# A change to a kernel

A Trainium2 kernel in Tile. Each change is traced through the code before it is run; then its result is given, and at the end why.

## The inputs

From the reference program:

~~~python
D_MODEL = 1024
BATCH = 1
SEQ = 256
DEPTH = 2
GRID_W = 64
CTX_LEN = 256
EPS = 1e-6
MLSTM_HEADS = 8
MLSTM_DQK = 64
MLSTM_DV = 64
MLSTM_CONV = 3
MLSTM_CHUNK = 64
DIFF_HEADS = 4
DIFF_DQK = 64
DIFF_DV = 128
ROPE_BASE = 10000.0
Q_BLOCK = 128
CONV_WIDTH = 31
D_FF = 2816
N_EXPERTS = 8
TOP_K = 2
D_FF_EXPERT = 2816
MOE_BLOCK = 128
MQK = MLSTM_HEADS * MLSTM_DQK
MV = MLSTM_HEADS * MLSTM_DV
MG = 4 * MLSTM_HEADS
DQK = DIFF_HEADS * 2 * DIFF_DQK
DVW = DIFF_HEADS * DIFF_DV
OFF_MQ = 0
OFF_MK = OFF_MQ + MQK
OFF_MV = OFF_MK + MQK
OFF_MO = OFF_MV + MV
OFF_MG = OFF_MO + MV
OFF_DQ = OFF_MG + MG
OFF_DK = OFF_DQ + DQK
OFF_DV = OFF_DK + DQK
IN0_WIDTH = OFF_DV + DVW
MIX0_WIDTH = MV + DVW
kernel_name = 'hybrid_mlstm_diffattn_conformer_moe_dit'
F32 = jnp.float32
~~~

The reference program's inputs, by name, type and shape:

~~~text
x: float32 [1, 256, 1024]
c: float32 [1, 1024]
ctx: float32 [1, 256, 1024]
c_ctx: float32 [1024]
l0_mod_w: float32 [1024, 6144]
l0_mod_b: float32 [6144]
l0_mix_pre_g: float32 [1024]
l0_mix_post_g: float32 [1024]
l0_w_in: float32 [1024, 3616]
l0_mlstm_gate_b: float32 [32]
l0_mlstm_conv_w: float32 [3, 1024]
l0_mlstm_norm_g: float32 [512]
l0_lambda_q1: float32 [64]
l0_lambda_k1: float32 [64]
l0_lambda_q2: float32 [64]
l0_lambda_k2: float32 [64]
l0_diff_norm_g: float32 [512]
l0_w_out: float32 [1024, 1024]
l0_ffn_pre_g: float32 [1024]
l0_ffn_post_g: float32 [1024]
l0_ffn_w1: float32 [1024, 2816]
l0_ffn_w3: float32 [1024, 2816]
l0_ffn_w2: float32 [2816, 1024]
l1_mod_w: float32 [1024, 6144]
l1_mod_b: float32 [6144]
l1_mix_pre_g: float32 [1024]
l1_mix_post_g: float32 [1024]
l1_conv_pw1_w: float32 [1024, 2048]
l1_conv_pw1_b: float32 [2048]
l1_conv_dw_w: float32 [31, 1024]
l1_conv_dw_b: float32 [1024]
l1_conv_ln_g: float32 [1024]
l1_conv_ln_b: float32 [1024]
l1_conv_pw2_w: float32 [1024, 1024]
l1_conv_pw2_b: float32 [1024]
l1_ffn_pre_g: float32 [1024]
l1_ffn_post_g: float32 [1024]
l1_router_w: float32 [1024, 8]
l1_moe_w1: float32 [8, 1024, 2816]
l1_moe_w3: float32 [8, 1024, 2816]
l1_moe_w2: float32 [8, 2816, 1024]
~~~

## The kernel

This version passes the check below. Parts that the changes do not touch are left out, as marked.

~~~python
import math
from contextlib import ExitStack
import numpy as np
import concourse.bass as bass
import concourse.tile as tile
from concourse import mybir
from concourse._compat import with_exitstack
F32 = mybir.dt.float32
F32R = mybir.dt.float32r
I32 = mybir.dt.int32
U32 = mybir.dt.uint32
AF = mybir.ActivationFunctionType
ALU = mybir.AluOpType
AX = mybir.AxisListType
P = 128
D = 1024
KT = D // P
T = 256
TT = T // P
S = 512
DFF = 2816
NE = 8
EPS = 1e-6
NEG = -1.0e30
LAM_INIT = 0.8 - 0.6 * math.exp(-0.3 * 0)
UW = 2048
HW = T + 32
NV = 2
# ... lines 29 to 45 left out
CST, CST_W = _const_layout()
CST_A = CST["cos"][0]
CST_B = CST["mask"][0]
def _constants():
    c = np.zeros((P, CST_W), np.float32)
    def put(n, a):
        o, w = CST[n]
        c[: a.shape[0], o : o + w] = a
# ... lines 54 to 59 left out
    inv = (f32(10000.0) ** (-np.arange(0, 32, 2, dtype=f32) / f32(32))).astype(f32)
# ... lines 61 to 87 left out
COL, COL_W = _col_layout()
def _columns(i):
    c = np.zeros((P, COL_W), np.float32)
    def put(n, a):
        o, w = COL[n]
        c[: a.shape[0], o : o + w] = a
    def v(a):
        a = np.asarray(a).reshape(-1)
        return a.reshape(-1, P).T
# ... lines 97 to 122 left out
    def add(key, a):
        idx[key] = len(us)
        us.append(np.asarray(a).reshape(P, -1))
    def wst(w, c0):
        return w[:, c0 : c0 + 256].reshape(KT, P, 2, P).transpose(1, 2, 0, 3)
    def wst8(w, c0):
        return w[:, c0 : c0 + 256].reshape(KT, P, 256).transpose(1, 0, 2)
    def tst(w, k0, c0, n=512):
        nk = UW // n
        return w[k0 * P : (k0 + nk) * P, c0 : c0 + n].reshape(nk, P, n).transpose(1, 0, 2)
# ... lines 133 to 183 left out
def build(ctx: ExitStack, tc: tile.TileContext, d, unit, dbg=None):
    nc = tc.nc
    dbg = dbg or (lambda *a: None)
    sb = ctx.enter_context(tc.tile_pool(name="sb", bufs=1))
    ps = ctx.enter_context(tc.tile_pool(name="ps", bufs=4, space=bass.MemoryType.PSUM))
    ctr = [0]
    def nm(s):
        ctr[0] += 1
        return f"{s}_{ctr[0]}"
# ... lines 193 to 195 left out
    RING = {"raw": 4, "whi": 4, "wlo": 4}
    pos_ = {"raw": 0, "whi": 0, "wlo": 0}
    def tl(shape, tag, dt=F32, bufs=1):
        pool = sb
        for n, tags in (("l0", L0), ("l1", L1)):
            if tag in tags:
                pool, bufs = pools[n], tags[tag]
        return pool.tile(shape, dt, tag=tag, name=nm(tag), bufs=RING.get(tag, bufs))
    HW_ = UW // 2
    def ring(tag, dt=F32, w=UW):
        n2 = L1[tag + "2"] if "l1" in pools else 0
        q = pos_[tag] % (RING[tag] + n2)
        pos_[tag] += 1
        return tl([P, w], tag if q < RING[tag] else tag + "2", dt)
    def open_pool(n):
        pools[n] = tc.tile_pool(name=n, bufs=1)
        guard = pools[n]
        pools[n] = guard.__enter__()
        return guard
    def pm(tag="mm"):
        return ps.tile([P, 512], F32, tag=tag, name=nm(tag))
    V, A, G, PE = nc.vector, nc.scalar, nc.gpsimd, nc.tensor
    def mm(out, lhsT, rhs, start, stop):
        PE.matmul(out, lhsT, rhs, start=start, stop=stop)
    def f(ap):
        return ap.bitcast(F32)
    guard = open_pool("l0")
    xt = tl([P, TT, D], "x")
# ... lines 224 to 233 left out
    def late_loads():
        nc.sync.dma_start(cst2, d["cst"][:, CST_A:CST_B])
        nc.sync.dma_start(mask0, d["cst"][:, CST_B:])
    def K(n, a=0, b=None):
        o, w = CST[n]
        src, o = (cst, o) if o < CST_A else (cst2, o - CST_A)
        return src[:, o + a : o + (w if b is None else b)]
    def C(n, a=0, b=None):
        o, w = COL[n]
        return col[:, o + a : o + (w if b is None else b)]
    ident = K("ident")
# ... lines 245 to 249 left out
    room = []
    def raw(key, src=None):
        src = d["w"][unit[key]] if src is None else src
        tag = room.pop(0) if room else "raw"
        if tag == "xn":
            t = [tl([P, HW_], tag, bufs=2) for _ in range(2)]
            for q in range(2):
                nc.sync.dma_start(t[q], src[:, HW_ * q : HW_ * q + HW_])
            return t
        t = ring("raw") if tag == "raw" else tl([P, UW], tag)
        nc.sync.dma_start(t, src)
        return t[:, :HW_], t[:, HW_:]
    pre = {}
    def split(key, tag=None):
        if key in pre:
            return pre.pop(key)
        return halves(raw(key), tag)
    def ready(*keys):
        for k in keys:
            pre[k] = split(k)
    def half(r, q, room=None):
        cq = slice(HW_ * q, HW_ * q + HW_)
        rq = r[q]
        if room is None:
            hi = ring("whi", F32R, HW_)
            lo = ring("wlo", F32R, HW_)
        else:
            hi, lo = (t[:, cq] for t in room)
        A.copy(hi, rq)
        V.tensor_tensor(lo, rq, f(hi), ALU.subtract)
        return hi, lo
    def halves(r, tag=None):
        room = None if tag is None else [tl([P, UW], tag, F32R) for _ in range(2)]
        return [half(r, q, room) for q in range(2)]
    class Ahead:
        def __init__(self, keys):
            self.todo = [(k, q) for k in keys for q in range(2)]
            self.have = {}
        def step(self, n=1):
            for k, q in self.todo[:n]:
                if (k, q) in self.have:
                    continue
                if q == 0:
                    self.r = raw(k)
                self.have[k, q] = half(self.r, q)
            del self.todo[:n]
        def get(self, k, q):
            while (k, q) not in self.have:
                self.step()
            return self.have.pop((k, q))
    def by_k(half, n):
        return [t.rearrange("p (k c) -> p k c", k=n) for t in half]
    def hilo(src, hi, lo):
        A.copy(hi, src)
        V.tensor_tensor(lo, src, f(hi), ALU.subtract)
# ... lines 305 to 307 left out
    def modulation_input():
        A.activation(sct, C("c", 0, 16), AF.Tanh, scale=0.5)
        V.tensor_scalar(sct, sct, 1.0, 0.5, ALU.add, ALU.mult)
        V.tensor_tensor(sc, sct, C("c", 0, 16), ALU.mult)
        V.tensor_copy(scb[:, :, 0:16], sc[:, 0:8].unsqueeze(2).to_broadcast([P, KT, 16]))
        V.tensor_copy(scb[:, :, 16:32], sc[:, 8:16].unsqueeze(2).to_broadcast([P, KT, 16]))
    modc = [tl([P, 48], "modc0"), tl([P, 48], "modc1")]
    ugain = tl([P, 2, KT], "ugain")
    ushift = tl([P, 2, KT], "ushift")
    def mod_finish(l, g, pr, bank="aux"):
        rt = tl([P, 512], "cv", bufs=2)
        A.copy(rt, pr)
        pt = pm(bank)
        for b in range(4):
            PE.transpose(pt[:, P * b : P * b + P], rt[:, P * b : P * b + P], ident)
        v = pt.rearrange("p (b c i) -> p b c i", b=4, c=4)
        w = slice(16 * g, 16 * g + 16)
        mb = C("modb%d" % l)[:, w].rearrange("p (c b) -> p b c", b=4)
        V.tensor_tensor(modc[l][:, w].rearrange("p (c b) -> p b c", b=4), v[:, :, :, 0], mb, ALU.add)
    def mod_first(k, r):
        pr = pm("aux")
        for q in range(2):
            for c in range(4):
                kk = 2 * c + q
                mm(pr[32 * c : 32 * c + 32, :T], scb[:, kk, :], r[c // 2][:, T * (kk % 4) : T * (kk % 4) + T], q == 0, q == 1)
        rt = tl([P, T], "v32", bufs=2)
        A.copy(rt, pr[:, :T])
        return k, rt
    def mod_second(k, rt):
        pt = pm("aux")
        for s in range(2):
            mm(pt[:, 2 * s : 2 * s + 2], rt[:, P * s : P * s + P], K("msel"), True, True)
        b = C("modb0")
        V.tensor_scalar(ushift[:, :, k], pt[:, 0:2], b[:, k : k + 1], None, ALU.add)
        V.tensor_scalar(ugain[:, :, k], pt[:, 2:4], b[:, 8 + k : 9 + k], 1.0, ALU.add, ALU.add)
        V.tensor_scalar(ugain[:, :, k], ugain[:, :, k], C("g00", k, k + 1), None, ALU.mult)
    def mod_steps(l, g):
        pr = pm("mm")
        for k in range(KT):
            r = raw(("mod", l, g, k))
            for c in range(4):
                mm(pr[32 * c : 32 * c + 32, :], scb[:, k, :], r[c // 2][:, 512 * (c % 2) : 512 * (c % 2) + 512], k == 0, k == KT - 1)
            if k < KT - 1:
                yield
        mod_finish(l, g, pr)
        yield
    def mod_steps_v(l, g):
        acc = [tl([P, UW // 2], "xn", bufs=2) for _ in range(2)]
# ... lines 356 to 371 left out
    def fill(n=1000):
        while background and n > 0:
            if next(background[0], 0) == 0:
                background.pop(0)
            else:
                n -= 1
    def gain(g, scale):
        t = tl([P, 8], nm("gain"))
        V.scalar_tensor_tensor(t, scale, 1.0, g, ALU.add, ALU.mult)
        return t
    def rowb(colv, tag="gp"):
        t = tl([P, D], tag)
        for h in range(2):
            p_ = pm("aux")
            for k in range(4):
                PE.transpose(p_[:, P * k : P * k + P], colv[:, 4 * h + k : 4 * h + k + 1].to_broadcast([P, P]), ident)
            A.copy(t[:, 512 * h : 512 * h + 512], p_)
        return t
    def split_k(t):
        return [t[:, k, :] for k in range(t.shape[1])]
    def rstd_tok(ss, n, width):
        m = tl([P, n], nm("ms"))
        V.tensor_scalar(m, ss, 1.0 / width, EPS, ALU.mult, ALU.add)
        r = tl([P, n], nm("rs"))
        G.tensor_tensor(r, m, mhalf[:, :n], ALU.pow)
        return r
    def normed(src, t):
        ss = tl([P, 3], nm("ss"))
        for c in range(2):
            jk = tl([P, 512], "cvt", mybir.dt.bfloat16, bufs=2)
            A.activation(jk, src[:, t, 512 * c : 512 * c + 512], AF.Square, accum_out=ss[:, c : c + 1])
        V.tensor_tensor(ss[:, 2:3], ss[:, 0:1], ss[:, 1:2], ALU.add)
        r = rstd_tok(ss[:, 2:3], 1, D)
        xs = tl([P, D], "xn", bufs=2)
        for c in range(2):
            cs = slice(512 * c, 512 * c + 512)
            V.tensor_scalar(xs[:, cs], src[:, t, cs], r, None, ALU.mult)
        return xs
    def turn(xs, evac):
        for kp in range(KT // 2):
            pt = pm("aux")
            for j in range(2):
                for t in range(TT):
                    kk = P * (2 * kp + j)
                    PE.transpose(pt[:, T * j + P * t : T * j + P * t + P], xs[t][:, kk : kk + P], ident)
            evac(kp, pt)
    def turn_norm(src, evac):
        turn([normed(src, t) for t in range(TT)], evac)
    def affine(kp, src, gcol, scol, hi2, lo2, keep=None):
        v = tl([P, 2, T], "cv", bufs=2) if keep is None else keep[:, 2 * kp : 2 * kp + 2, :]
        for j in range(2):
            k = 2 * kp + j
            A.activation(v[:, j], src[:, j], AF.Identity, bias=scol[:, k : k + 1], scale=gcol[:, k : k + 1])
        V.tensor_copy(hi2, v)
        V.tensor_tensor(lo2, v, f(hi2), ALU.subtract)
    def prenorm(src, gcol, scol, hi, lo, keep=None):
        def evac(kp, pt):
            k2 = slice(2 * kp, 2 * kp + 2)
            affine(kp, pt.rearrange("p (j t) -> p j t", j=2), gcol, scol, hi[:, k2], lo[:, k2], keep)
        turn_norm(src, evac)
    def postnorm(ys, gp):
        for t in range(TT):
            ss = tl([P, 3], nm("ss"))
            w = tl([P, D], "xn", bufs=2)
            for c in range(2):
                cs = slice(512 * c, 512 * c + 512)
                jk = tl([P, 512], "cvt", mybir.dt.bfloat16, bufs=2)
                A.activation(jk, ys[t][c], AF.Square, accum_out=ss[:, c : c + 1])
                V.tensor_tensor(w[:, cs], ys[t][c], gp[:, cs], ALU.mult)
            V.tensor_tensor(ss[:, 2:3], ss[:, 0:1], ss[:, 1:2], ALU.add)
            r = rstd_tok(ss[:, 2:3], 1, D)
            for c in range(2):
                cs = slice(512 * c, 512 * c + 512)
                V.scalar_tensor_tensor(xt[:, t, cs], w[:, cs], r, xt[:, t, cs], ALU.mult, ALU.add)
    def rms_part(src, o):
        jk = tl([P, 512], "cvt", mybir.dt.bfloat16, bufs=2)
        A.activation(jk, src, AF.Square, scale=D**-0.5, accum_out=o)
    def rms_inv(ss):
        m = tl([P, 1], nm("ms"))
        V.tensor_scalar(m, ss[:, 0:1], ss[:, 1:2], EPS, ALU.add, ALU.add)
        r = tl([P, 1], nm("rs"))
        G.tensor_tensor(r, m, mhalf[:, :1], ALU.pow)
        return r
    class Norms:
        def __init__(self, ys, gp):
            self.ys, self.gp = ys, gp
            self.w = [tl([P, D], "xn", bufs=2) for _ in range(TT)]
            self.sy, self.sx = ([tl([P, 2], nm("ss")) for _ in range(TT)] for _ in range(2))
        def part(self, src, o):
            jk = tl([P, 512], "cvt", mybir.dt.bfloat16, bufs=2)
            A.activation(jk, src, AF.Square, scale=D**-0.5, accum_out=o)
        def inv(self, ss):
            m = tl([P, 1], nm("ms"))
            V.tensor_scalar(m, ss[:, 0:1], ss[:, 1:2], EPS, ALU.add, ALU.add)
            r = tl([P, 1], nm("rs"))
            G.tensor_tensor(r, m, mhalf[:, :1], ALU.pow)
            return r
        def y(self, t, c):
            self.part(self.ys[t][c], self.sy[t][:, c : c + 1])
            cs = slice(512 * c, 512 * c + 512)
            V.tensor_tensor(self.w[t][:, cs], self.ys[t][c], self.gp[:, cs], ALU.mult)
        def x(self, t):
            r = self.inv(self.sy[t])
            for c in range(2):
                cs = slice(512 * c, 512 * c + 512)
                V.scalar_tensor_tensor(xt[:, t, cs], self.w[t][:, cs], r, xt[:, t, cs], ALU.mult, ALU.add)
                self.part(xt[:, t, cs], self.sx[t][:, c : c + 1])
        def over(self, t, r):
            xs = tl([P, D], "xn", bufs=2)
            V.tensor_scalar(xs[:, :512], xt[:, t, :512], r, None, ALU.mult)
            A.mul(xs[:, 512:], xt[:, t, 512:], r)
            return xs
    def turned(src):
        out = []
        for b in range(2):
            pt = pm("aux")
            for k in range(4):
                kk = P * (4 * b + k)
                PE.transpose(pt[:, P * k : P * k + P], src[:, kk : kk + P], ident)
            out.append(pt.rearrange("p (k t) -> p k t", k=4))
        return out
    def fence_after(*ins):
        fence = ExitStack()
        for i in ins:
            fence.enter_context(tc.issue_after(i.ins))
        return fence
    def boundary(ys, gp, evac, lo_part):
        N = Norms(ys, gp)
        N.y(0, 0)
        N.y(0, 1)
        N.x(0)
        r = N.inv(N.sx[0])
        N.y(1, 0)
        xs0 = N.over(0, r)
        N.y(1, 1)
        b0 = turned(xs0)
        e0 = evac(0, 0, b0[0])
        N.x(1)
        r = N.inv(N.sx[1])
        lo_part(0, 0, e0)
        e1 = evac(0, 1, b0[1])
        b1 = turned(N.over(1, r))
        e0 = evac(1, 0, b1[0])
        lo_part(1, 0, e0)
        e2 = evac(1, 1, b1[1])
        lo_part(0, 1, e1)
        return fence_after(*lo_part(1, 1, e2))
    def modulate(gcol, scol, hi, lo):
        def evac(t, b, pt):
            v = tl([P, 4, P], "cv", bufs=2)
            for j in range(4):
                k = 4 * b + j
                i = A.activation(v[:, j], pt[:, j], AF.Identity, bias=scol[:, k : k + 1], scale=gcol[:, k : k + 1])
            return v, i
        def lo_part(t, b, v):
            for h in range(2):
                o = (slice(None), slice(4 * b + 2 * h, 4 * b + 2 * h + 2), slice(P * t, P * t + P))
                vh = v[0][:, 2 * h : 2 * h + 2]
                V.tensor_copy(hi[o], vh)
                i = V.tensor_tensor(lo[o], vh, f(hi)[o], ALU.subtract)
            return v[1], i
        return evac, lo_part
    ET = mybir.EngineType
    def in_order(*engines):
        return tc.manual_schedule(engines=set(engines or (ET.PE, ET.DVE, ET.Activation)))
    xT = [tl([P, KT, T], "W8") for _ in range(2)]
    def keep_x(z):
        return lambda kp, pt: V.tensor_copy(xT[z][:, 2 * kp : 2 * kp + 2, :], pt.rearrange("p (j t) -> p j t", j=2))
    uh2 = [tl([P, 4, S], "U8", F32R) for _ in range(2)]
    ul2 = [tl([P, 4, S], t, F32R) for t in ("U8", "W8")]
    uh = [uh2[k // 4][:, k % 4, :] for k in range(KT)]
    ul = [ul2[k // 4][:, k % 4, :] for k in range(KT)]
    def modulated(z, kp):
        k2, tz = slice(2 * kp % 4, 2 * kp % 4 + 2), slice(T * z, T * z + T)
        affine(kp, xT[z][:, 2 * kp : 2 * kp + 2, :], ugain[:, z], ushift[:, z], uh2[kp // 2][:, k2, tz], ul2[kp // 2][:, k2, tz])
    vc_ = tl([P, 24, 66], "W8")
# ... lines 548 to 553 left out
    def tstat_half(pv, half, kk0, ts):
        h, l = by_k(half, 2)
        for t in ts:
            ts_ = slice(P * t, P * t + P)
            for k in range(2):
                kk = kk0 + k
                mm(pv[t], uh[kk][:, ts_], h[:, k], kk == 0, False)
                mm(pv[t], uh[kk][:, ts_], l[:, k], False, False)
                mm(pv[t], ul[kk][:, ts_], h[:, k], False, kk == KT - 1)
# ... lines 563 to 579 left out
    W = halves(rv)
# ... lines 581 to 622 left out
    def wstat(half, out, n0, n1):
        h, l = by_k(half, KT)
        for k in range(KT):
            mm(out, h[:, k], uh[k][:, n0:n1], k == 0, False)
            mm(out, h[:, k], ul[k][:, n0:n1], False, False)
            mm(out, l[:, k], uh[k][:, n0:n1], False, k == KT - 1)
    qq = tl([P, 2, 4, T], "W8")
    qT, dqT = qq[:, 0], qq[:, 1]
    for j2 in range(2):
        W = split(("q", j2))
# ... lines 633 to 664 left out
    IG = tl([8, 2, S], "pT", bufs=2)
    LF = tl([8, 2, S], "pT", bufs=2)
# ... lines 667 to 672 left out
    A.activation(r8a, r8a, AF.Exp, scale=-1.0)
    A.activation(r8a, r8a, AF.Ln, bias=onec[:8])
    V.scalar_tensor_tensor(LF, LF, 0.0, r8a, ALU.min, ALU.subtract)
    def rev(ap):
        return bass.AP(tensor=ap.tensor, offset=ap.offset + ap.shape[1] - 1, ap=[list(ap.ap[0]), [-1, ap.shape[1]]])
    BC = r8b
# ... lines 679 to 685 left out
    CS = r8a
# ... lines 687 to 696 left out
    MR = tl([8, 2, T], "cv", bufs=2)
    for dr in range(2):
        src, dst = CS[:, dr, 0:T], MR[:, dr, :]
# ... lines 700 to 702 left out
    EM = tl([8, 2, T], "cv", bufs=2)
    V.tensor_tensor(EM, BC[:, :, 0:T], MR, ALU.add)
    A.activation(EM, EM, AF.Exp, scale=-1.0)
# ... lines 706 to 709 left out
    WI = tl([8, 2, T], "cvt", bufs=2)
# ... lines 711 to 731 left out
    for j2 in range(2):
        W = split(("k", j2))
# ... lines 734 to 748 left out
    def tstat4(key, evac):
        pv = [pm("mm") for _ in range(4)]
        for j in range(2):
            W = split((key, j))
            fill(1)
            for q in range(2):
                tstat_half(pv, W[q], 4 * j + 2 * q, range(4))
        for t in range(4):
            evac(t, pv[t])
# ... lines 758 to 776 left out
    def rope(src, dst):
        a = tl([P, T], "cvt", bufs=2)
        b = tl([P, T], "cvt", bufs=2)
        V.tensor_tensor(a, src, K("cos"), ALU.mult)
        V.stream_shuffle(b, src, [(i + 16) % 32 for i in range(32)])
        V.tensor_tensor(b, b, K("sin"), ALU.mult)
        V.tensor_tensor(dst, a, b, ALU.add)
    for j2 in range(2):
        W = split(("dq", j2))
# ... lines 786 to 794 left out
    for j2 in range(2):
        W = split(("dk", j2))
# ... lines 797 to 808 left out
    for j2 in range(2):
        W = split(("o", j2))
# ... lines 811 to 821 left out
    BLK = ([(0, 0), (0, 1), (1, 0)], [(0, 1), (1, 0), (1, 1)])
# ... lines 823 to 825 left out
    def state_query(i):
        pw = pm("aux")
        sel = selp[:, P * i : P * i + P]
        mm(pw, sel, WIh, True, False)
        mm(pw, sel, WIl, False, True)
        V.tensor_tensor(qw[:, i], pw.rearrange("p (r t) -> p r t", r=2), qT[:, i, :].unsqueeze(1).to_broadcast([P, 2, T]), ALU.mult)
# ... lines 832 to 887 left out
    def head_norm_t(src, r):
        c = src.shape[2]
        w = tl([P, TT, P], "v32", bufs=2)
        V.tensor_tensor(w.rearrange("p t (c e) -> p t c e", c=c), src, r.unsqueeze(3).to_broadcast([P, TT, c, P // c]), ALU.mult)
        pt = pm("aux")
        for t in range(TT):
            PE.transpose(pt[:, P * t : P * t + P], w[:, t, :], ident)
        return pt[:, :T]
    def pair_rstd(i):
        m = tl([P, TT, 2], nm("pm"))
        V.tensor_scalar(m, ssm[:, :, 2 * i : 2 * i + 2], 1.0 / 64, EPS, ALU.mult, ALU.add)
        r = tl([P, TT, 2], nm("pr"))
        G.tensor_tensor(r, m, mhalf[:, 0:4].rearrange("p (t c) -> p t c", t=TT), ALU.pow)
        return r
    def pair_out(i, r):
        pt = head_norm_t(hm[:, :, 2 * i : 2 * i + 2, :], r)
        v = tl([P, T], "v32", bufs=2)
        V.tensor_tensor(v, pt, sgo[:, i, :], ALU.mult)
        hilo(v, mh[:, i, :], ml[:, i, :])
# ... lines 907 to 937 left out
    def diff_b(h, t):
        e = ess.pop((h, t))
        if t == 0:
            pTs[h] = tl([P, 4, T], "pT", bufs=2)
        pt = pm("aux")
        for kt in range(4):
            PE.transpose(pt[:, P * kt : P * kt + P], e[:, P * kt : P * kt + P], ident)
        A.copy(pTs[h][:, :, P * t : P * t + P], pt.rearrange("p (k t) -> p k t", k=4))
# ... lines 946 to 959 left out
    def diff_out(h):
        pt = head_norm_t(*dif.pop(h))
        g = dng8[:, h : h + 1]
        A.mul(mh[:, 4 + h, :], pt, g)
        V.scalar_tensor_tensor(ml[:, 4 + h, :], pt, g, f(mh)[:, 4 + h, :], ALU.mult, ALU.subtract)
# ... lines 965 to 998 left out
    def tstat2(keys, hT, lT, tag, then, extra=None):
        ys = [[None, None], [None, None]]
        for c in range(2):
            for t in range(TT):
                ys[t][c] = pm("aux")
        def part(c, t, kk, h, l):
            ts_ = slice(P * t, P * t + P)
            mm(ys[t][c], hT[:, kk, ts_], h, kk == 0 and extra is None, False)
            mm(ys[t][c], hT[:, kk, ts_], l, False, False)
            mm(ys[t][c], lT[:, kk, ts_], h, False, kk == KT - 1)
# ... lines 1009 to 1013 left out
        for j in range(2):
            W = [split(keys + (0, j)), split(keys + (1, j), tag)]
# ... lines 1016 to 1030 left out
    def gprow(m, a, pcol):
        t = tl([P, 8], nm("gpc"))
        V.tensor_tensor(t, m[:, a : a + 8], pcol, ALU.mult)
        return rowb(t)
    gp = gprow(m0, 16, C("p00"))
    ys = tstat2(("wout",), mh, ml, "W8", [("f1", 0), ("f3", 0)])
# ... lines 1037 to 1046 left out
    gp = gprow(m0, 40, C("p01"))
    ys = [[pm("aux") for _ in range(2)] for _ in range(TT)]
    def ffn_a(jj):
        pp = []
        for n in ("f1", "f3"):
            W = split((n, jj))
# ... lines 1053 to 1062 left out
    def ffn_b(jj, k, t, c, hhl, W):
        hh, hl = hhl[:, 0], hhl[:, 1]
        h, l = W[k]
        ts_, cs = slice(P * t, P * t + P), slice(512 * c, 512 * c + 512)
        a, z = jj == 0 and k == 0, jj == 10 and k == 1
        mm(ys[t][c], hh[:, k, ts_], h[:, cs], a, False)
        mm(ys[t][c], hh[:, k, ts_], l[:, cs], False, False)
        mm(ys[t][c], hl[:, k, ts_], h[:, cs], False, z)
    prev = None
    for jj in range(11):
# ... lines 1073 to 1076 left out
        if prev is not None and jj < 10:
            W = split(("f2", jj - 1))
# ... lines 1079 to 1092 left out
    m1 = modc[1]
# ... lines 1094 to 1107 left out
    def conv_shift(k):
        hd = hdram.tile([P, HW], F32, tag="hd", name=nm("hd"), bufs=4)
        nc.sync.dma_start(hd, hp[k])
        x4 = x4s[k % 3]
        for j in range(4):
            nc.sync.dma_start(x4[32 * j : 32 * j + 32], hd[:, j : j + HW - 4].rearrange("(c p) t -> p c t", c=4))
    def conv(k):
        w4 = w4s[k // 2][k % 2].rearrange("p (b c) -> p b c", c=32)
        x4 = x4s[k % 3]
        pk = pm("mm")
        for q in range(8):
            for c in range(4):
                mm(pk[32 * c : 32 * c + 32, :T], w4[:, 8 * c + q, :], x4[:, c, 4 * q : 4 * q + T], q == 0, q == 7)
        convolved(k, pk[:, :T], C("dwb", k, k + 1))
    def conv_v(k):
        o, w = cvo[:, k, :], C("dwv", 31 * k, 31 * k + 31)
        V.tensor_scalar(o, hp[k][:, 0:T], w[:, 0:1], C("dwb", k, k + 1), ALU.mult, ALU.add)
        for j in range(1, 31):
            yield
            V.scalar_tensor_tensor(o, hp[k][:, j : j + T], w[:, j : j + 1], o, ALU.mult, ALU.add)
        convolved(k, o, None)
        yield
    on = tl([P, P], "on")
# ... lines 1131 to 1134 left out
    def sums(n, k):
        q = tl([P, T], "v32", bufs=2)
        A.activation(q, cvo[:, k, :], AF.Square)
        for g, src in ((n % 2, cvo[:, k, :]), (2 + n % 2, q)):
            mm(psum_[32 * g : 32 * g + 32, :T], one[:, :32], src, n < 2, n >= KT - 2)
# ... lines 1140 to 1162 left out
    def drain(n=0):
        while len(pend) > n:
            sums(*pend.pop(0))
    hdram = ctx.enter_context(tc.tile_pool(name="hdram", bufs=1, space=bass.MemoryType.DRAM))
    def glu(jj, pp):
        for j in range(2):
            k = 2 * jj + j
            s = tl([P, 512], "cv", bufs=2)[:, :T]
            A.activation(s, pp[1][:, T * j : T * j + T], AF.Tanh, bias=b2[:, 8 + k : 9 + k], scale=0.5)
            A.activation(s, s, AF.Copy, bias=0.5, scale=0.5)
            V.scalar_tensor_tensor(hp[k][:, 15 : 15 + T], pp[0][:, T * j : T * j + T], C("pw1b", k, k + 1), s, ALU.add, ALU.mult)
            if k < NV:
                background.append(conv_v(k))
# ... lines 1176 to 1221 left out
    gp = gprow(m1, 16, C("p10"))
# ... lines 1223 to 1236 left out
    for q in (1, 0):
        for t in range(TT):
            j = TT * q + t
            PE.transpose(prs[:, P * j : P * j + P], rc[:, q, t : t + 1].to_broadcast([P, P]), ident)
    order.__exit__(None, None, None)
    sh = tl([P, KT, T], "B8", F32R, bufs=6)
    sl = tl([P, KT, T], "B8", F32R, bufs=6)
    for k in range(KT):
        v = tl([P, T], "v32", bufs=2)
        V.tensor_tensor(v, cvo[:, k, :], prs[:, T : 2 * T], ALU.mult)
        V.tensor_tensor(v, v, prs[:, 0:T], ALU.subtract)
        A.activation(v, v, AF.Silu, bias=C("lnb", k, k + 1), scale=C("lng", k, k + 1))
        hilo(v, sh[:, k, :], sl[:, k, :])
    def addb(acc, c):
        for k in range(4):
            j = 4 * c + k
            mm(acc[:, P * k : P * k + P], C("pw2b", j, j + 1).to_broadcast([P, P]), ident, k == 0, False)
    gmoe, smoe = gain(C("g11"), m1[:, 32:40]), m1[:, 24:32]
    rw = tl([P, KT, NE], "rwg")
    V.tensor_tensor(rw, C("rw").rearrange("p (k e) -> p k e", k=KT), gmoe.unsqueeze(2).to_broadcast([P, KT, NE]), ALU.mult)
    pl = pm("mm")
    for k in range(KT):
        mm(pl[:, :NE], smoe[:, k : k + 1].to_broadcast([P, P]), C("rw", NE * k, NE * k + NE), k == 0, k == KT - 1)
    lb = tl([P, NE], "lb")
    V.tensor_copy(lb, pl[:, :NE])
    with in_order(ET.PE):
        ys = tstat2(("pw2",), sh, sl, "B8", [("m1", 0, 0, 0), ("m3", 0, 0, 0), ("m1", 0, 0, 1)], extra=addb)
    room += ["raw"] * 6 + ["B8"] * 3 + ["xn"] + (["raw"] * 6 + ["B8"] * 2) * 33
    xT_ = tl([P, KT, T], "B8")
    tkh = tl([P, TT, D], "B8", F32R)
    tkl = tl([P, TT, D], "B8", F32R)
    lg = tl([P, TT, NE], "lg")
    s0 = tl([P, TT, NE], "s0")
    sel = tl([P, TT, NE], "sel")
    gt = tl([P, TT, NE], "gt")
    pos = tl([P, TT, NE], "pos")
    mx8 = tl([P, TT, 8], "mx8")
    ix8 = tl([P, TT, 8], "ix8", U32)
# ... lines 1275 to 1277 left out
    def copied(t, banks, engs):
        for b in range(2):
            engs[b](xT_[:, 4 * b : 4 * b + 4, P * t : P * t + P], banks[b])
    def logits(t):
        for k in range(KT):
            mm(plg[t][:, :NE], xT_[:, k, P * t : P * t + P], rw[:, k], k == 0, k == KT - 1)
    def top2(t, r):
        l, m, i = lg[:, t], mx8[:, t], ix8[:, t]
        V.scalar_tensor_tensor(l, plg[t][:, :NE], r, lb, ALU.mult, ALU.add)
        V.max(m, l)
        V.max_index(i, m, l)
        V.tensor_copy(ixf[:, t], i[:, 0:2])
        V.tensor_scalar(s0[:, t], K("iota8"), ixf[:, t, 0:1], None, ALU.is_equal)
        V.scalar_tensor_tensor(sel[:, t], K("iota8"), ixf[:, t, 1:2], s0[:, t], ALU.is_equal, ALU.add)
    def parts(t, c, xs):
        cs = slice(512 * c, 512 * c + 512)
        hilo(xs[:, cs], tkh[:, t, cs], tkl[:, t, cs])
    def slots(t):
        pp = pm("mm")
        mm(pp[:, :NE], K("tri"), sel[:, t], True, t == 0)
        if t:
            mm(pp[:, :NE], one, sel[:, 0], False, True)
        V.tensor_copy(pos[:, t], pp[:, :NE])
    def onehot(dst, iota_eq, selc):
        V.tensor_scalar(dst, K("iota"), iota_eq, selc, ALU.is_equal, ALU.mult)
    def gather(Os, hdst, ldst, w_, hi_copy=A.copy, kps=range(KT // 2)):
        for kp in kps:
            p_ = pm("aux")
            for j in range(2):
                ks = P * (2 * kp + j)
                for t in range(TT):
                    for n, src in enumerate((tkh, tkl)):
                        mm(p_[:, w_ * j : w_ * j + w_], src[:, t, ks : ks + P], Os[t], t + n == 0, t + n == 2)
            v = tl([P, 2, T], "cvt", bufs=2)[:, :, :w_]
            for j in range(2):
                k = 2 * kp + j
                i = A.activation(v[:, j], p_[:, w_ * j : w_ * j + w_], AF.Identity, bias=smoe[:, k : k + 1], scale=gmoe[:, k : k + 1])
            h = hdst[:, 2 * kp : 2 * kp + 2, :w_]
            hi_copy(h, v)
            i2 = V.tensor_tensor(ldst[:, 2 * kp : 2 * kp + 2, :w_], v, f(h), ALU.subtract)
        return i, i2
    def pair_onehot(e, O, t):
        for e2 in range(2):
            onehot(O[:, t, e2, :], pos[:, t, e + e2 : e + e2 + 1], sel[:, t, e + e2 : e + e2 + 1])
    def pair_gather(O, hi_copy=A.copy, kps=range(4)):
        return gather([O[:, t] for t in range(TT)], gTh, gTl, T, hi_copy, kps)
    with in_order():
        N = Norms(ys, gp)
# ... lines 1326 to 1328 left out
        N.x(0)
        r0 = N.inv(N.sx[0])
        b0 = turned(xt[:, 0])
        copied(0, b0, (A.copy, V.tensor_copy))
        logits(0)
        N.y(1, 1)
        xs0 = N.over(0, r0)
        N.x(1)
        r1 = N.inv(N.sx[1])
        b1 = turned(xt[:, 1])
        top2(0, r0)
        copied(1, b1, (V.tensor_copy, A.copy))
        logits(1)
        parts(0, 0, xs0)
        parts(0, 1, xs0)
        slots(0)
        O = O0 = tl([P, TT, 2, P], "oh", F32R)
        pair_onehot(0, O, 0)
        xs1 = N.over(1, r1)
        parts(1, 0, xs1)
        top2(1, r1)
        slots(1)
        pair_onehot(0, O, 1)
        parts(1, 1, xs1)
        gTh = tl([P, KT, T], "B8", F32R)
        gTl = tl([P, KT, T], "B8", F32R)
        i2 = pair_gather(O, V.tensor_copy, range(2))
    fence = fence_after(*i2)
    dbg("x2", xt)
    acc = None
    class Expert:
        def __init__(self, load, gTh, gTl, ss_, OTe, gcol, first):
            self.load, self.gTh, self.gTl, self.ss_ = load, gTh, gTl, ss_
            self.OTe, self.gcol, self.first = OTe, gcol, first
            self.s, self.hhl, self.yp = {}, {}, None
        def up(self, j, mid={}):
            w_ = 512 if j < 5 else 256
            pp = [pm("mm") for _ in range(2)]
            for h in range(2 if j < 5 else 1):
                for n in range(2):
                    W = self.load(("m1", "m3")[n], j, h)
                    if (h, n) in mid:
                        mid[h, n]()
                    nk = UW // w_
                    o = pp[n][:, :w_]
                    for k in range(nk):
                        kk = nk * h + k
                        hv, lv_ = by_k(W[k // (nk // 2)], nk // 2)
                        q = k % (nk // 2)
                        mm(o, self.gTh[:, kk, self.ss_], hv[:, q], kk == 0, False)
                        mm(o, self.gTh[:, kk, self.ss_], lv_[:, q], False, False)
                        mm(o, self.gTl[:, kk, self.ss_], hv[:, q], False, kk == KT - 1)
            s = tl([P, 512], "cv", bufs=2)
            A.activation(s[:, :w_], pp[0][:, :w_], AF.Silu)
            V.tensor_tensor(s[:, :w_], s[:, :w_], pp[1][:, :w_], ALU.mult)
            self.s[j] = s
        def turn(self, j):
            nf = 4 if j < 5 else 2
            s = self.s.pop(j)
            pt = pm("aux")
            for q in range(nf):
                PE.transpose(pt[:, P * q : P * q + P], s[:, P * q : P * q + P], ident)
            hhl = tl([P, 2, 4, P], "pT", F32R, bufs=2)
            hilo(pt[:, : nf * P].rearrange("p (k s) -> p k s", k=nf), hhl[:, 0, :nf], hhl[:, 1, :nf])
            self.hhl[j] = hhl
        def down(self, j):
            if self.yp is None:
                self.yp = [pm("aux") for _ in range(2)]
            hhl = self.hhl.pop(j)
            hh, hl = hhl[:, 0], hhl[:, 1]
            for h in range(2 if j < 5 else 1):
                W = self.load("m2", j, h)
                for k in range(2):
                    hv, lv_ = W[k]
                    q = 2 * h + k
                    for c in range(2):
                        cs = slice(512 * c, 512 * c + 512)
                        a, z = j == 0 and q == 0, j == 5 and q == 1
                        mm(self.yp[c], hh[:, q, :], hv[:, cs], a, False)
                        mm(self.yp[c], hh[:, q, :], lv_[:, cs], False, False)
                        mm(self.yp[c], hl[:, q, :], hv[:, cs], False, z)
        def combine(self):
            nonlocal acc
            if acc is None:
                acc = tl([P, TT, D], "B8")
            yh = tl([P, D], "xn", F32R, bufs=2)
            yl = tl([P, D], "xn", F32R, bufs=2)
            for c in range(2):
                cs = slice(512 * c, 512 * c + 512)
                hilo(self.yp[c], yh[:, cs], yl[:, cs])
            for t in range(TT):
                for c in range(2):
                    cs = slice(512 * c, 512 * c + 512)
                    p_ = pm("aux")
                    mm(p_, self.OTe[:, P * t : P * t + P], yh[:, cs], True, False)
                    mm(p_, self.OTe[:, P * t : P * t + P], yl[:, cs], False, True)
                    if self.first:
                        V.tensor_scalar(acc[:, t, cs], p_, self.gcol(t), None, ALU.mult)
                    else:
                        V.scalar_tensor_tensor(acc[:, t, cs], p_, self.gcol(t), acc[:, t, cs], ALU.mult, ALU.add)
    def gates():
        V.tensor_tensor(gg[:, :, 1], mx8[:, :, 1], mx8[:, :, 0], ALU.subtract)
        A.activation(gg[:, :, 1], gg[:, :, 1], AF.Exp)
        V.tensor_scalar(gg[:, :, 0], gg[:, :, 1], 1.0, None, ALU.add)
        V.reciprocal(gg[:, :, 0], gg[:, :, 0])
        V.tensor_tensor(gg[:, :, 1], gg[:, :, 1], gg[:, :, 0], ALU.mult)
        s1 = tl([P, TT, NE], "s1")
        V.tensor_tensor(s1, sel, s0, ALU.subtract)
        for t in range(TT):
            V.tensor_scalar(gt[:, t, :], s0[:, t, :], gg[:, t, 0:1], None, ALU.mult)
            V.scalar_tensor_tensor(gt[:, t, :], s1[:, t, :], gg[:, t, 1:2], gt[:, t, :], ALU.mult, ALU.add)
        pcnt = pm("mm")
        for t in range(TT):
            mm(pcnt[:, 0:8], one, sel[:, t, :], t == 0, t == TT - 1)
        cmax = tl([P, 1], "cmax")
        V.tensor_reduce(cmax, pcnt[:, 0:8], AX.X, ALU.max)
        cmi = tl([P, 1], "cmi", I32)
        V.tensor_copy(cmi, cmax)
        return cmi
    dbg("gt", gt)
    dbg("pos", pos)
    dbg("sel", sel)
    def pair(e):
        if e:
            O = tl([P, TT, 2, P], "oh", F32R)
            for t in range(TT):
                pair_onehot(e, O, t)
        else:
            O = O0
        OT = tl([P, 2, T], "oht", F32R)
        def turn_sel():
            pt = pm("aux")
            for e2 in range(2):
                for t in range(TT):
                    q = T * e2 + P * t
                    PE.transpose(pt[:, q : q + P], f(O)[:, t, e2, :], ident)
            A.copy(OT, pt.rearrange("p (e t) -> p e t", e=2))
        late[:] = [turn_sel, lambda: pair_gather(O)]
        return [
            Expert(
                lambda n, j, h, e=e + e2: split((n, e, j, h)),
                gTh, gTl, slice(P * e2, P * e2 + P), OT[:, e2, :],
                lambda t, e=e + e2: gt[:, t, e : e + 1], e + e2 == 0,
            )
            for e2 in range(2)
        ]
    late = []
    ex = pair(0)
    steps = [(e, j) for e in range(NE) for j in range(6)]
    for i, (e, j) in enumerate(steps):
        if i:
            e0, j0 = steps[i - 1]
            mid = {((1, 0) if j < 5 else (0, 1)): lambda: ex[e0].turn(j0)}
        else:
            mid = {(0, 1): lambda: pair_gather(O0, V.tensor_copy, range(2, 4))}
        ex[e].up(j, mid)
        if i == 0:
            late[0]()
            fence.close()
            cmi = gates()
            gp = gprow(m1, 40, C("p11"))
        if e % 2 == 1 and e + 1 < NE:
            if j == 3:
                ex += pair(e + 1)
                late[0]()
            if j == 5:
                late[1]()
        if i:
            ex[e0].down(j0)
            if j0 == 5:
                ex[e0].combine()
    ex[-1].turn(5)
    ex[-1].down(5)
    ex[-1].combine()
    over = nc.values_load(cmi[0:1, 0:1], min_val=0, max_val=T)
    with tc.If(over > P):
        with tc.For_i(0, NE, 1) as e:
            colv = tl([P, 3, TT], "ovc")
            for n, src in enumerate((pos, sel, gt)):
                V.tensor_copy(colv[:, n, :], src[:, :, bass.ds(e, 1)].rearrange("p t o -> p (t o)"))
            V.tensor_scalar(colv[:, 0, :], colv[:, 0, :], float(-P), None, ALU.add)
            O2 = tl([P, TT, P], "cv", F32R, bufs=2)
            OT2 = tl([P, T], "cvt", F32R, bufs=2)
            pt = pm("aux")
            for t in range(TT):
                onehot(O2[:, t, :], colv[:, 0, t : t + 1], colv[:, 1, t : t + 1])
                PE.transpose(pt[:, P * t : P * t + P], f(O2)[:, t, :], ident)
            A.copy(OT2, pt[:, :T])
            g2h = tl([P, KT, P], "B8", F32R, bufs=4)
            g2l = tl([P, KT, P], "B8", F32R, bufs=4)
            gather([O2[:, t, :] for t in range(TT)], g2h, g2l, P)
            nu = unit[("m1", 1, 0, 0)] - unit[("m1", 0, 0, 0)]
            def load(n, j, h):
                u = unit[(n, 0, j, h)]
                return halves(raw(None, d["w"][bass.ds(e * nu + u, 1)].rearrange("o p c -> p (o c)")))
            x2 = Expert(load, g2h, g2l, slice(0, P), OT2, lambda t: colv[:, 2, t : t + 1], False)
            for j in range(6):
                x2.up(j)
                x2.turn(j)
                x2.down(j)
            x2.combine()
    dbg("acc", acc)
    postnorm([[acc[:, t, 512 * c : 512 * c + 512] for c in range(2)] for t in range(TT)], gp)
    nc.sync.dma_start(d["out"].rearrange("(t p) d -> p t d", p=P), xt)
    guard.__exit__(None, None, None)
def arrays_of(inputs):
    inputs = {k: np.asarray(v) for k, v in inputs.items()}
    us, idx = _weights(inputs)
    w = np.empty((len(us), P, UW), np.float32)
    for n, u in enumerate(us):
        w[n] = u
    wg = inputs["l0_w_in"][:, 2048:2080].reshape(KT, P, 32).transpose(1, 0, 2)
    return {
        "x": np.ascontiguousarray(inputs["x"].reshape(T, D)),
        "ctx": np.ascontiguousarray(inputs["ctx"].reshape(T, D)),
        "cols": _columns(inputs),
        "cst": _constants(),
        "wg": np.ascontiguousarray(wg),
        "w": w,
    }, idx
def kernel(**inputs):
    import concourse.bacc as bacc
    from concourse.bass_utils import run_bass_kernel_spmd
    arrays, idx = arrays_of(inputs)
    nc = bacc.Bacc("TRN2", target_bir_lowering=False, num_devices=1)
    d = {k: nc.dram_tensor(k, a.shape, mybir.dt.from_np(a.dtype), kind="ExternalInput").ap() for k, a in arrays.items()}
    d["out"] = nc.dram_tensor("out", (T, D), F32, kind="ExternalOutput").ap()
    with tile.TileContext(nc) as tc:
        build(tc, d, idx)
    r = run_bass_kernel_spmd(nc, [arrays], core_ids=[0])
    return r.results[0]["out"].reshape(1, T, D)
~~~

## The check

Each version is built for the chip and then run in the instruction-level simulator with its race detector on. The run must end, and the outputs must be finite and agree with the reference within bounds. A version can fail by a data race, a semaphore race, a deadlock, NaN or inf, wrong values, a read of memory that it has not written, or a refusal by the build. The simulator fills memory that was never written with NaN and refuses most reads of bytes that still belong to an earlier tile. Tile gives a tile its slot at its first write; tiles of one tag take their slots in the order in which the code first writes them, while other ready work may be reordered; a deadlock over slots is found when the kernel is built. The race detector takes semaphore waits and drains, with what follows from them, as order. Queue order serves between TensorE's matmuls and transposes, except in the row-tile case below; on another engine it does not order a compute instruction's write after an earlier compute instruction's read, whatever the distance. It also counts as data races, when nothing orders them, two engines on one PSUM bank and 32-partition quadrant, reads included; two matmuls from different row tiles of one tiling mode into one bank and quadrant; and two Pool instructions in which different Q7 cores both read or both write the same 16 partitions, the cores being counted from each operand's start partition. A wait on an engine's compute instruction covers its earlier compute instructions. Most reads of SBUF or PSUM bytes last written under another tensor's name are refused, padding included.

## Change 1, to the kernel above

~~~diff
--- before.py
+++ after.py
@@ -1357,9 +1357,9 @@
     dbg("x2", xt)
     acc = None
     class Expert:
-        def __init__(self, load, gTh, gTl, ss_, OTe, gcol, first):
+        def __init__(self, load, gTh, gTl, ss_, OTe, gcol, first=False, bank="aux"):
             self.load, self.gTh, self.gTl, self.ss_ = load, gTh, gTl, ss_
-            self.OTe, self.gcol, self.first = OTe, gcol, first
+            self.OTe, self.gcol, self.first, self.bank = OTe, gcol, first, bank
             self.s, self.hhl, self.yp = {}, {}, None
         def up(self, j, mid={}):
             w_ = 512 if j < 5 else 256
@@ -1385,7 +1385,7 @@
         def turn(self, j):
             nf = 4 if j < 5 else 2
             s = self.s.pop(j)
-            pt = pm("aux")
+            pt = pm(self.bank)
             for q in range(nf):
                 PE.transpose(pt[:, P * q : P * q + P], s[:, P * q : P * q + P], ident)
             hhl = tl([P, 2, 4, P], "pT", F32R, bufs=2)
@@ -1419,7 +1419,7 @@
             for t in range(TT):
                 for c in range(2):
                     cs = slice(512 * c, 512 * c + 512)
-                    p_ = pm("aux")
+                    p_ = pm(self.bank)
                     mm(p_, self.OTe[:, P * t : P * t + P], yh[:, cs], True, False)
                     mm(p_, self.OTe[:, P * t : P * t + P], yl[:, cs], False, True)
                     if self.first:
@@ -1472,6 +1472,34 @@
             )
             for e2 in range(2)
         ]
+    def overflow():
+        over = nc.values_load(cmi[0:1, 0:1], min_val=0, max_val=T)
+        with tc.If(over > P):
+            with tc.For_i(0, NE, 1) as e:
+                colv = tl([P, 3, TT], "ovc")
+                for n, src in enumerate((pos, sel, gt)):
+                    V.tensor_copy(colv[:, n, :], src[:, :, bass.ds(e, 1)].rearrange("p t o -> p (t o)"))
+                V.tensor_scalar(colv[:, 0, :], colv[:, 0, :], float(-P), None, ALU.add)
+                O2 = tl([P, TT, P], "cv", F32R, bufs=2)
+                OT2 = tl([P, T], "cvt", F32R, bufs=2)
+                pt = pm("aux")
+                for t in range(TT):
+                    onehot(O2[:, t, :], colv[:, 0, t : t + 1], colv[:, 1, t : t + 1])
+                    PE.transpose(pt[:, P * t : P * t + P], f(O2)[:, t, :], ident)
+                A.copy(OT2, pt[:, :T])
+                g2h = tl([P, KT, P], "B8", F32R, bufs=4)
+                g2l = tl([P, KT, P], "B8", F32R, bufs=4)
+                gather([O2[:, t, :] for t in range(TT)], g2h, g2l, P)
+                nu = unit[("m1", 1, 0, 0)] - unit[("m1", 0, 0, 0)]
+                def load(n, j, h):
+                    u = unit[(n, 0, j, h)]
+                    return halves(raw(None, d["w"][bass.ds(e * nu + u, 1)].rearrange("o p c -> p (o c)")))
+                x2 = Expert(load, g2h, g2l, slice(0, P), OT2, lambda t: colv[:, 2, t : t + 1], bank="mm")
+                for j in range(6):
+                    x2.up(j)
+                    x2.turn(j)
+                    x2.down(j)
+                x2.combine()
     late = []
     ex = pair(0)
     steps = [(e, j) for e in range(NE) for j in range(6)]
@@ -1498,35 +1526,11 @@
             if j0 == 5:
                 ex[e0].combine()
     ex[-1].turn(5)
+    last = raw(("m2", NE - 1, 5, 0))
+    overflow()
+    ex[-1].load = lambda *k: halves(last)
     ex[-1].down(5)
     ex[-1].combine()
-    over = nc.values_load(cmi[0:1, 0:1], min_val=0, max_val=T)
-    with tc.If(over > P):
-        with tc.For_i(0, NE, 1) as e:
-            colv = tl([P, 3, TT], "ovc")
-            for n, src in enumerate((pos, sel, gt)):
-                V.tensor_copy(colv[:, n, :], src[:, :, bass.ds(e, 1)].rearrange("p t o -> p (t o)"))
-            V.tensor_scalar(colv[:, 0, :], colv[:, 0, :], float(-P), None, ALU.add)
-            O2 = tl([P, TT, P], "cv", F32R, bufs=2)
-            OT2 = tl([P, T], "cvt", F32R, bufs=2)
-            pt = pm("aux")
-            for t in range(TT):
-                onehot(O2[:, t, :], colv[:, 0, t : t + 1], colv[:, 1, t : t + 1])
-                PE.transpose(pt[:, P * t : P * t + P], f(O2)[:, t, :], ident)
-            A.copy(OT2, pt[:, :T])
-            g2h = tl([P, KT, P], "B8", F32R, bufs=4)
-            g2l = tl([P, KT, P], "B8", F32R, bufs=4)
-            gather([O2[:, t, :] for t in range(TT)], g2h, g2l, P)
-            nu = unit[("m1", 1, 0, 0)] - unit[("m1", 0, 0, 0)]
-            def load(n, j, h):
-                u = unit[(n, 0, j, h)]
-                return halves(raw(None, d["w"][bass.ds(e * nu + u, 1)].rearrange("o p c -> p (o c)")))
-            x2 = Expert(load, g2h, g2l, slice(0, P), OT2, lambda t: colv[:, 2, t : t + 1], False)
-            for j in range(6):
-                x2.up(j)
-                x2.turn(j)
-                x2.down(j)
-            x2.combine()
     dbg("acc", acc)
     postnorm([[acc[:, t, 512 * c : 512 * c + 512] for c in range(2)] for t in range(TT)], gp)
     nc.sync.dma_start(d["out"].rearrange("(t p) d -> p t d", p=P), xt)
~~~

### Trace

**1. The diff, hunk by hunk.**
- `Expert.__init__`: `first` gets a default, and a new argument `bank="aux"` is stored as `self.bank`.
- `turn`: the transpose target becomes `pm(self.bank)`. This touches the PSUM tags "aux" and "mm", 4 slots each, one bank per slot.
- `combine`: `p_` becomes `pm(self.bank)`.
- `overflow()`: the If/For_i block becomes a function and `x2` gets `bank="mm"`. Tags: "ovc", "cv", "cvt", "aux", "mm", "B8", "pT", "xn", and those of the raw, "whi" and "wlo" rings.
- Tail: after `ex[-1].turn(5)` come `last = raw(("m2", NE - 1, 5, 0))`, `overflow()`, a replaced `load`, then `down(5)` and `combine()`. The old block after `combine()` is gone.

**2. Names and arguments.** `pair` passes seven positional values, ending with `e + e2 == 0` for `first`, so its experts keep `bank="aux"`. `x2` passes six positionals plus `bank="mm"`, so `first` is False. `cmi` is bound in `build` at `i == 0`, before the call. `For_i ... as e` is local to `overflow`, and `load` closes over that `e`. Inside the block `acc` is read only in `combine`, which holds `nonlocal acc`. Every name resolves.

**3. Are the last weights the right ones?** `down(5)` runs `range(1)` and calls `self.load("m2", 5, 0)`. The lambda takes those three values and returns `halves(last)`. The old path was `split(("m2", 7, 5, 0))`, which is `halves(raw(key), None)`. `raw` returns two 1024-column views, and `half(r, q)` uses `r[0]` and `r[1]`. The unit and the two W entries are the same, now split after the block.

**4. PSUM "aux" across the block.** Expert 7's `yp` is made in `down(0)`, at step (7, 1), and receives products through `down(4)`. Its last matmuls now follow the overflow, so two of the four aux slots stay held.
- Inside: `pt = pm("aux")` is transposed into and evacuated by `A.copy(OT2, ...)`. `gather` then makes four `p_`, one per kp, each read by two activations. Two free slots serve them in turn.
- `x2.down(0)` makes `x2.yp`, two more. Held: 2 + 2 = 4, exactly the limit.
- Does anything want a fifth? `x2.turn(1)` through `x2.turn(5)` come while both `yp` pairs are held; with "aux" each would wait for ever. `pt = pm(self.bank)` sends them to "mm".
- `x2.combine` reads `yp` by `hilo`, and its four `p_` also go to "mm".

Expert 6's `yp` ended at step (7, 0). Four slots are enough.

**5. PSUM "mm".** `x2.up(j)` takes two; their readers are the Silu and the multiply. `x2.turn(j)` takes one, read by `hilo`. `x2.combine` takes four in sequence, each with one reader. Expert 7's last `pp` pair has its readers in `up(5)`, traced earlier, and nothing in "mm" waits for an instruction after the block. This tag closes.

**6. Is the open accumulation of `yp` disturbed?** The Trainium skill's PSUM page says that a `first_mm` matmul clears the written-bits of its own 2 KiB bank on the quadrants written, and of no other bank. Every tile of `pm` is a [P, 512] fp32 tile, one whole bank. Expert 7's two tiles stay live, so no matmul of the block lands there. `down(5)` has `a` False, since `j == 0` fails; its matmuls add, and `z` at `q == 1` ends the group. The partial sums survive either branch.

**7. Bank conflicts from the new "mm" use.** `hilo(pt...)` reads one bank from ScalarE and then VectorE. The VectorE subtract also reads `f(hi)`, which `A.copy` writes, so a semaphore separates the two reads. In `combine` only VectorE reads `p_`. Reuse of an mm slot waits on the earlier tile's readers. The transposes and matmuls are full 128-row operations, so no two row tiles share a bank.

**8. The raw buffer held across the block.** Is `last` a tile that the block must reuse? With three units preloaded through `tstat2`'s list (its body is partly left out), 264 − 3 = 261 units go through `room`, and `last` is entry 260. (260 − 10) % 8 = 2, so it is "raw", given by `ring("raw")` as "raw" or "raw2". This is the entry the old `split` took at the same point, so later entries do not shift.
- Inside, 33 loads are traced: 13 from `room` (nine "raw", four "B8"), then 20 from the ring.
- Each raw tile is read only by its own copy and subtract. One free slot per tag therefore lets them pass one by one.
- "raw" has 4 slots; minus `last`, 3 remain.
- If `last` is "raw2", that tag needs two slots. The count `L1["raw2"]` is left out. The pattern of six "raw" entries per cycle suits 4 + 2, but this is an inference.

On the printed lines no cycle appears here.

**9. The other buffers held across it.** `ex[-1].turn(5)` leaves one "pT" tile live. `x2.turn(j)` needs one and `x2.down(j)` frees it before the next; the printed `bufs=2` serves that. Any override in the left-out L1 table is not visible. `OT` has tag "oht", which the block does not write. In "cv", the last `s` has its final reader in `turn(5)`. "xn" is taken by `x2.combine` and afterwards by expert 7's `combine`, one pair after the other.

**10. "B8".** `gTh` and `gTl` are last read in `up(5)` of expert 7, before the block. Inside, `tkh`, `tkl`, `acc`, `g2h` and `g2l` are live, with raw tiles beside them. `last` is not in this tag, so the load equals the former one.

**11. Values and `acc`.** Expert 0 wrote `acc` with `first` True, long before. `x2` adds with `scalar_tensor_tensor`, then expert 7 adds. Only the order of fp32 additions differs, and only when the branch runs. `postnorm` still follows both. With the branch skipped, expert 7 adds as before.

**12. Data in flight over the branch.** The DMA into `last` is issued before the If and read after it. The read is a tracked dependency, so `half`'s `A.copy` and subtract get their waits whether or not the body ran. `values_load` reads `cmi`, written by `V.tensor_copy` in `gates()` at `i == 0`; that order is tracked too. The removed block had no hand-written waits to lose.

**13. Weighing.** No certain fault was met. The tightest new holding is aux at 4 of 4, closed by `pt = pm(self.bank)` and `p_ = pm(self.bank)` with `bank="mm"`. The remaining doubt is a slot deadlock at build, if the unseen "raw2" or "pT" count were one. The riskiest new access is the late matmul into `yp` after the block, closed by the tile's continued life and `a` being False. The forecast is that the version will pass.

Verdict before the run: it passes the check (chance of passing: 79 in 100).

### Result

The version deadlocked.

~~~text
DeadlockException: Deadlock detected!
Tile aux_2740_13000 (needed by I-12980, BassTileConditionalBlock from kernel.py::1477) is waiting for a slot of tag 'aux' of pool 'ps' (bufs=4); only 2 of that tag's slots are held (by aux_2592_12352, aux_2593_12353), but this control-flow block can't start until as many are free as its body uses.
If the tiles on a line above must be live at the same time, raise bufs= for their tag or give some of them another tag.
  line 1560, in kernel: with tile.TileContext(nc) as tc:
~~~

## Why change 1 failed

Another version passed the same check. Against the failing version (the hunks that bear on the fault; 3 others are left out):

~~~diff
--- before.py
+++ after.py
@@ -1300,9 +1302,9 @@
         V.tensor_copy(pos[:, t], pp[:, :NE])
     def onehot(dst, iota_eq, selc):
         V.tensor_scalar(dst, K("iota"), iota_eq, selc, ALU.is_equal, ALU.mult)
-    def gather(Os, hdst, ldst, w_, hi_copy=A.copy, kps=range(KT // 2)):
+    def gather(Os, hdst, ldst, w_, hi_copy=A.copy, kps=range(KT // 2), bank="aux"):
         for kp in kps:
-            p_ = pm("aux")
+            p_ = pm(bank)
             for j in range(2):
                 ks = P * (2 * kp + j)
                 for t in range(TT):
@@ -1482,14 +1488,14 @@
                 V.tensor_scalar(colv[:, 0, :], colv[:, 0, :], float(-P), None, ALU.add)
                 O2 = tl([P, TT, P], "cv", F32R, bufs=2)
                 OT2 = tl([P, T], "cvt", F32R, bufs=2)
-                pt = pm("aux")
+                pt = pm("mm")
                 for t in range(TT):
                     onehot(O2[:, t, :], colv[:, 0, t : t + 1], colv[:, 1, t : t + 1])
                     PE.transpose(pt[:, P * t : P * t + P], f(O2)[:, t, :], ident)
                 A.copy(OT2, pt[:, :T])
                 g2h = tl([P, KT, P], "B8", F32R, bufs=4)
                 g2l = tl([P, KT, P], "B8", F32R, bufs=4)
-                gather([O2[:, t, :] for t in range(TT)], g2h, g2l, P)
+                gather([O2[:, t, :] for t in range(TT)], g2h, g2l, P, bank="mm")
                 nu = unit[("m1", 1, 0, 0)] - unit[("m1", 0, 0, 0)]
                 def load(n, j, h):
                     u = unit[(n, 0, j, h)]
@@ -1526,14 +1532,26 @@
             if j0 == 5:
                 ex[e0].combine()
     ex[-1].turn(5)
-    last = raw(("m2", NE - 1, 5, 0))
+    ex[-1].down(5)
     overflow()
-    ex[-1].load = lambda *k: halves(last)
-    ex[-1].down(5)
-    ex[-1].combine()
-    dbg("acc", acc)
-    postnorm([[acc[:, t, 512 * c : 512 * c + 512] for c in range(2)] for t in range(TT)], gp)
-    nc.sync.dma_start(d["out"].rearrange("(t p) d -> p t d", p=P), xt)
+    od = d["out"].rearrange("(t p) d -> p t d", p=P)
+    with in_order():
+        N = Norms([[acc[:, t, 512 * c : 512 * c + 512] for c in range(2)] for t in range(TT)], gp, "whi")
+        ys = ex[-1].parts()
+        for t in range(TT):
+            for c in range(2):
+                ex[-1].back(ys, t, c)
+        r = []
+        for t in range(TT):
+            N.y(t, 0)
+            N.y(t, 1)
+            r.append(N.inv(N.sy[t]))
+        for t in range(TT):
+            for c in range(2):
+                N.add(t, c, r[t])
+                if t or c:
+                    cs = slice(512 * c * t, 512 * c + 512)
+                    nc.sync.dma_start(od[:, t, cs], xt[:, t, cs])
     guard.__exit__(None, None, None)
 def arrays_of(inputs):
     inputs = {k: np.asarray(v) for k, v in inputs.items()}
~~~

The message names an `aux` tile needed by the conditional block. Only two of the tag's four slots are held, and the block waits for as many to be free as its body uses.

The two held tiles are likely expert 7's `self.yp = [pm("aux") for _ in range(2)]`. They are made in `down(0)` and read last in `ex[-1].combine()`, which the change moves after `overflow()`. The body asks for `aux` in `pt = pm("aux")`, in four `p_` of `gather`, and in the two tiles of `x2.yp`: seven tiles, so more than two slots. The block waits for slots that only code after it frees.

In the passing kernel `combine()` came before the If, so no `yp` was held there.

The repair cures it. `pt = pm("mm")` and `gather(..., bank="mm")` leave only `x2.yp` in `aux`, and two slots are free. Expert 7's `yp` is still held across `overflow()`, since `parts()` follows it. The repair also puts `down(5)` before the block and drops `last`, so no `raw` buffer or `pT` tile waits across it.

On a chip. The build stops while the instructions are being ordered, so no program exists and nothing reaches a chip.

The trace in hindsight. Step 4 went wrong: "Two free slots serve them in turn" and "Held: 2 + 2 = 4, exactly the limit". It counted tiles live at one moment and assumed that the block needs free slots only for those, as straight-line code does. By the message an If can't start until as many slots are free as its body uses, so its whole demand should have been set against what stays held across it: seven `aux` tiles in the body, so more than the two slots free. The printed `pt = pm("aux")`, `p_ = pm("aux")` and `yp` lines give that count.

Steps 8 and 9 rest on the same assumption. "One free slot per tag therefore lets them pass one by one" does not hold for a block while `last` is held, and one free `pT` slot was called enough for a body with six turns. Whether those tags would also have stopped the build is not run; the message names only `aux`, and the repair holds neither across the block. Step 13 ranked `aux` as tightest but closed it by the same count.

To carry over. When a change moves a `tc.If` block between a tile's first write and its last read, count for each pool tag the slots that the block's whole body uses against those left free by tiles held across it that the body does not itself use, not only the tiles live at each moment inside.
